# A change to a kernel

A Trainium2 kernel in raw Bass. Each change is traced through the code before it is run; then its result is given, and at the end why.

## The inputs

From the reference program:

~~~python
D_MODEL = 1024
BATCH = 1
SEQ = 1024
DEPTH = 1
DEC_BATCH = 8
DEC_SEQ = 1
PAST_LEN = 1024
PAGE_SIZE = 128
ATTN_HEADS = 16
ATTN_KV_HEADS = 4
HEAD_DIM = 64
ATTN_GROUP = ATTN_HEADS // ATTN_KV_HEADS
WINDOW = 128
ATTN_BLOCK = WINDOW
REL_BUCKETS = 32
REL_MAX_DIST = 128
RWKV_HEAD = 64
RWKV_HEADS = D_MODEL // RWKV_HEAD
RWKV_DIM = RWKV_HEADS * RWKV_HEAD
LORA_W = 64
LORA_A = 64
LORA_G = 128
RWKV_IN = 3 * RWKV_DIM + LORA_W + LORA_A + LORA_G
Q_DIM = ATTN_HEADS * HEAD_DIM
KV_DIM = ATTN_KV_HEADS * HEAD_DIM
IN_TOTAL = Q_DIM + 2 * KV_DIM + RWKV_IN + 2 * D_MODEL
PEER_HEADS = 8
N_KEYS = 128
N_EXPERTS = N_KEYS * N_KEYS
PEER_TOPK = 16
PEER_KEY_DIM = 128
PEER_HALF = PEER_KEY_DIM // 2
PEER_BLOCK = 128
LN_EPS = 1e-5
GN_EPS = 64e-5
DEEPNORM_ALPHA = (2.0 * DEPTH) ** 0.25
DEEPNORM_BETA = (8.0 * DEPTH) ** -0.25
kernel_name = "hybrid_swa_rwkv7_peer_step"
~~~

The reference program's inputs, by name, type and shape:

~~~text
x_prompt: float32 [1, 1024, 1024]
x_sample: float32 [8, 1, 1024]
cache_win_k: float32 [1, 8, 128, 4, 64]
cache_win_v: float32 [1, 8, 128, 4, 64]
state_wkv: float32 [1, 8, 16, 64, 64]
state_shift: float32 [1, 8, 3328]
rel_bias: float32 [32, 16]
w_in: float32 [1, 1024, 6912]
attn_sinks: float32 [1, 16]
w_branch_attn: float32 [1, 1024, 1024]
w_branch_rwkv: float32 [1, 1024, 1024]
w_out: float32 [1, 1024, 1024]
rwkv_mu: float32 [1, 3328]
rwkv_w0: float32 [1, 1024]
rwkv_w_up: float32 [1, 64, 1024]
rwkv_a0: float32 [1, 1024]
rwkv_a_up: float32 [1, 64, 1024]
rwkv_g_up: float32 [1, 128, 1024]
rwkv_k_k: float32 [1, 1024]
rwkv_k_a: float32 [1, 1024]
rwkv_r_k: float32 [1, 1024]
rwkv_lnx_g: float32 [1, 1024]
rwkv_lnx_b: float32 [1, 1024]
ln1_g: float32 [1, 1024]
ln1_b: float32 [1, 1024]
peer_q: float32 [1, 1024, 1024]
peer_keys: float32 [1, 8, 2, 128, 64]
peer_u: float32 [1, 16384, 1024]
peer_v: float32 [1, 16384, 1024]
ln2_g: float32 [1, 1024]
ln2_b: float32 [1, 1024]
~~~

## The kernel

This version passes the check below. Parts that the changes do not touch are left out, as marked.

~~~python
import math
from contextlib import ExitStack, contextmanager
import numpy as np
import concourse.bass as bass
from concourse import mybir
F32 = mybir.dt.float32
U32 = mybir.dt.uint32
ALU = mybir.AluOpType
ACT = mybir.ActivationFunctionType
AX_X = mybir.AxisListType.X
P = 128
DM = 1024
KT = DM // P
NP = 1024
NS = 8
NT = NP + NS
# ... lines 17 to 26 left out
ALPHA = 2.0 ** 0.25
# ... lines 28 to 33 left out
Q_PAIR_K, Q_PAIR_R, Q_PAIR_V = 0, 1, 2
(C_MUK, C_MUR, C_MUV, C_W0, C_A0, C_KK, C_KA, C_RK, C_LG, C_LB) = range(10)
# ... lines 36 to 38 left out
PH, NKEY, TOPK = 8, 128, 16
# ... lines 40 to 65 left out
class Steps:
    def __init__(self, *names):
        self.at = {n: i + 1 for i, n in enumerate(names)}
        self.n = len(names)
        assert len(self.at) == self.n
    def after(self, name, turn=0):
        return turn * self.n + self.at[name]
class Part:
    def __init__(self, tag, t0, n, dec):
# ... lines 75 to 79 left out
        self.ng = 1 if self.N <= 512 else 2
        self.gn = self.N // self.ng
# ... lines 82 to 84 left out
        self.xw = self.ng * self.gz
        self.zw = self.z0 + self.xw
        assert self.gn * self.ng == self.N and self.zw >= 1 + self.N
    def grouped(self, ap):
        return ap.rearrange("p (a b) -> p a b", a=self.ng)
# ... lines 90 to 101 left out
class Chooser:
    def __init__(self, nc, T, link, rows=P, heads=PH):
        self.V, self.dve, self.T, self.link, self.n = nc.vector, None, T, link, 0
        self.rows, self.heads, self.at_once = rows, heads, min(2, heads)
    def lnk(self, ins):
        self.n += 1
        ins.then_inc(self.link, 1)
        self.dve.wait_ge(self.link, self.n)
    def best16(self, src, copy, val, idx):
        V = self.V
# ... lines 112 to 116 left out
    def row(self, n):
        c, x = n // self.heads, n % self.heads
        T = self.T
        self.best16(T["scs"][:, c, x * NKEY:(x + 1) * NKEY], T["s2"][:, :], T["sv"][:, c, x, :], T["si"][:, c, x, :])
    def sums(self, out, v):
        o, V, over = 0, self.V, lambda n: [self.rows, self.heads, n]
# ... lines 123 to 129 left out
        V, sif, si, cidx = self.V, self.T["sif"], self.T["si"], self.T["cidx"]
# ... lines 131 to 139 left out
    def best(self, x):
        T = self.T
        self.best16(T["cand"][:, x, :], T["c2"][:, :], T["fv"][:, x, :], T["fi"][:, x, :])
    def expert_of(self, x):
        V, T, H = self.V, self.T, self.at_once
# ... lines 145 to 167 left out
        V, gs = self.V, self.T["gs"]
# ... lines 169 to 191 left out
    def dve(self, dve, n):
        pass
# ... lines 194 to 197 left out
class Rows:
    def __init__(self, nc, A, sb, sem, blocks, later, h_also, RING, HB, LAG_W, LAG_V, first=None, begun=0):
# ... lines 200 to 204 left out
        self.NG = SLOTS // 4
        self.NGT = len(blocks) * self.NG
# ... lines 207 to 215 left out
        self.S = {n: sem("w_" + n) for n in names}
# ... lines 217 to 249 left out
    def sp(self, sp, n):
        for g in range(self.sp_at, min(self.sp_at + n, self.TOTAL + 3)):
            b, x = g // self.NG, g % self.NG
# ... lines 253 to 264 left out
    def pool(self, pool, n):
        for g in range(self.pool_at, min(self.pool_at + n, self.NGT + self.LAG_V)):
            if g % self.NG == 0 and g < self.NGT and g // self.NG + self.c0:
                pool.wait_ge(self.S["idx_done"], g // self.NG + self.c0)
# ... lines 269 to 283 left out
    def act(self, act, n):
        S, dots = self.S, self.dots
        for g in range(self.act_at, min(self.act_at + n, self.TOTAL)):
            x = g - 1
            if 0 <= x < self.NGT:
                o = slice(4 * (x % self.NG), 4 * (x % self.NG) + 4)
                act.wait_ge(S["used"], self.u_at(4 * x + 3) + 1)
                act.activation(dots[:, o], dots[:, o], ACT.Gelu).then_inc(S["gelu_done"], 1)
            b, x = g // self.NG, g % self.NG
            if x == self.LAG_V and b:
                act.wait_ge(S["var"], b)
                act.activation(self.rs[:, :], self.rs[:, :], ACT.Sqrt).then_inc(S["std"], 1)
# ... lines 296 to 304 left out
    def begin_dve(self, dve):
        self.ch.dve = dve
        for x in range(self.begun, self.NG):
            self.choose(dve, 0, self.first, x)
    def dve(self, dve, n):
        self.ch.dve = dve
        for s in range(self.dve_at, min(self.dve_at + n, 8 * self.TOTAL)):
            g, x = s // 8, s % 8
            if x < 4 and g < self.NGT:
                self.dot(dve, 4 * g + x)
            if x == 3 and 0 <= g - self.LAG_W < self.NGT:
                self.weights(dve, g - self.LAG_W)
            if x >= 4 and 0 <= g - self.LAG_V < self.NGT:
                self.add(dve, 4 * (g - self.LAG_V) + x - 4)
            if x == 7:
                self.rest(dve, g // self.NG, g % self.NG)
        self.dve_at += n
    def mark(self, dve, ins, s, v):
        ins.then_inc(s, 1)
        dve.wait_ge(s, v)
    def dot(self, dve, n):
        b, q, s, V, ring = n // SLOTS, self.u_at(n), n % SLOTS, self.nc.vector, self.ring
# ... lines 327 to 331 left out
    def weights(self, dve, y):
        o = slice(4 * (y % self.NG), 4 * (y % self.NG) + 4)
        gate = self.A["sb_gate"][self.blocks[y // self.NG]]
# ... lines 335 to 337 left out
        b, q, s, V = n // SLOTS, self.v_at(n), n % SLOTS, self.nc.vector
# ... lines 339 to 349 left out
        V, lnk = self.nc.vector, self.ch.lnk
# ... lines 351 to 355 left out
        V, lnk = self.nc.vector, self.ch.lnk
# ... lines 357 to 360 left out
    def rest(self, dve, b, x):
        S, V = self.S, self.nc.vector
        if x == self.NG - 1 and b < len(self.blocks):
# ... lines 364 to 372 left out
        S, V = self.S, self.nc.vector
# ... lines 374 to 387 left out
def project_plain(nc, A, pt, bg, plan):
    with ExitStack() as ctx:
        xT, ident = A["sb_xT"], A["sb_ident"]
        NG, GN, N = pt.ng, pt.gn, pt.N
# ... lines 392 to 395 left out
        zp = [ctx.enter_context(nc.psum_tensor(pt.tag + f"pzp{j}", [P, NG, 512], F32)) for j in range(2)]
# ... lines 397 to 436 left out
        def _(pe):
# ... lines 438 to 447 left out
            for u in range(N_PLAIN):
# ... lines 449 to 452 left out
                for g in range(NG):
# ... lines 454 to 504 left out
                pool.dma_start(A["tab"], tab[:, :].unsqueeze(1).broadcast_to([NH, P, 3 * WIN])).then_inc(tab_out, 16)
                pool.wait_ge(tab_out, 16)
            bg.pool(pool, sum(plan["groups"](u) for u in range(N_PLAIN)))
        @block.vector
        def _(dve):
            if pt.first:
                nc.vector.memset(relb[REL_ROWS - 1:REL_ROWS, :], 1.0).then_inc(ones_done, 1)
            bg.begin_dve(dve)
            bg.dve(dve, 8 * sum(plan["groups"](u) for u in range(N_PLAIN)))
# ... lines 514 to 523 stand in the diff
    n, N, NG, GN, GZ, ZW, z0, NC = pt.n, pt.N, pt.ng, pt.gn, pt.gz, pt.zw, pt.z0, pt.NC
    NSP = len(pt.spans)
    N_LORA = (3 if pt.first else 0) + 2 + (6 if dec else 4) + (2 if pt.last else 0)
    NLAST = 3 * NPAIR + 2
    N_PRE = N_LORA + 4
    with ExitStack() as ctx:
        xT, ident, bd = A["sb_xT"], A["sb_ident"], A["sb_bd"]
        sb = lambda n, s: ctx.enter_context(nc.sbuf_tensor(pt.tag + n, s, F32))
        sem = ctx.enter_context(signals(nc, pt.tag))
# ... lines 533 to 541 left out
        fk, fr, fv = sb("q_fk", [P, N]), sb("q_fr", [P, N]), sb("q_fv", [P, N])
        kkr, sq, tw, ta = sb("q_kkr", [P, N]), sb("q_sq", [P, N]), sb("q_tw", [P, N]), sb("q_ta", [P, N])
        kk, kp = sb("q_kk", [P, N]), sb("q_kp", [P, N])
        rk = fk
        kka = ta
        lcum, lprev = sb("q_lcum", [P, n]), sb("q_lprev", [P, n])
        D, Dp, Di = lcum, lprev, sb("q_Di", [P, n])
        wdec = sb("q_wdec", [P, NS])
        dend = sb("q_dend", [P, NC])
        reset = sb("q_reset", [P, n])
        gate, bonus = sb("q_gate", [P, N]), sb("q_bonus", [P, N])
# ... lines 553 to 555 left out
        zp = [ctx.enter_context(nc.psum_tensor(pt.tag + f"qzp{j}", [P, NG, 512], F32)) for j in range(2)]
        tp = [ctx.enter_context(nc.psum_tensor(pt.tag + f"qtp{j}", [P, 512], F32)) for j in range(2)] if dec else None
        rb = ctx.enter_context(nc.psum_tensor(pt.tag + "qrb", [P, NG, 512], F32))
        sums = ctx.enter_context(nc.psum_tensor(pt.tag + "qsums", [P, 512], F32))
        norm = sb("q_norm", [P, 2 * len(runs)])
        whole = [(slice(0, P), slice(0, 2 * (N // P)))] + ([(slice(0, N % P), slice(2 * (N // P), 2 * len(runs)))] if N % P else [])
# ... lines 562 to 564 left out
        pe_done, act_done, dve_done = sem("q_pe_done"), sem("q_act_done"), sem("q_dve_done")
# ... lines 566 to 580 left out
        def _(sp):
# ... lines 582 to 591 left out
            def store(p):
                sp.wait_ge(act_done, AC.after("g", p))
                for here, there in pt.spans:
                    sp.dma_start(A["gate"][p, :, there], gate[:, here]).then_inc(g_out, 16)
                for name, i in (("alpha", R_ALPHA), ("beta", R_BETA), ("kappa", R_KAPPA), ("rho", R_RHO),
                                ("betae", R_BETAE), ("kappae", R_KAPPAE)):
                    sp.wait_ge(dve_done, DV.after(name, p))
                    sp.dma_start(A["rw"][p, i, :, tokens], out[i][:, :]).then_inc(rw_out[i], 16)
                    if name == "rho":
                        sp.wait_ge(dve_done, DV.after("dend", p))
                        sp.dma_start(A["dend"][p, :, pt.t0 // CL:pt.t0 // CL + NC], dend[:, :]).then_inc(d_out, 16)
                sp.wait_ge(dve_done, DV.after("v_f", p))
                sp.dma_start(A["rw"][p, R_V, :, tokens], fv[:, PROMPT]).then_inc(rw_out[R_V], 16)
                sp.wait_ge(bonus_done, p + 1)
                for here, there in pt.spans:
                    sp.dma_start(A["bonus"][p, :, there], bonus[:, here]).then_inc(b_out, 16)
            load_up(0)
            load(2, 0)
            for p in range(NPAIR):
                if p + 1 < NPAIR:
                    sp.wait_ge(k_psum, p + 1)
                    load(0, p + 1)
                    sp.wait_ge(pe_done, PE.after("g", p))
                    load_up(p + 1)
                    for q, name in ((1, "r"), (2, "v")):
                        sp.wait_ge(pe_done, PE.after(name, p))
                        load(q, p + 1)
                bg.sp(sp, fetched(p))
# ... lines 620 to 625 left out
        def _(pe):
            def project(q, s, done, between=None):
                for g in range(NG):
                    for k in range(KT):
                        mm = pe.matmul(zp[s][:, g, 0:GZ], w[q][:, k, :], xT[:, k, g * GZ:(g + 1) * GZ],
                                       start=(k == 0), stop=(k == KT - 1))
                    if between is not None and g == 0 < NG - 1:
                        between()
                mm.then_inc(done, 1)
                if between is not None and NG == 1:
                    between()
            def squares(p):
                pe.wait_ge(dve_done, DV.after("sq", p))
                for i, (o, m) in enumerate(runs):
                    mm = pe.matmul(sums[0:m, 2 * i:2 * i + 2], sq[:, o:o + m], bd[:, 0:P:HD], start=True, stop=True)
                mm.then_inc(pe_done, 1)
            def spread(p):
                pe.wait_ge(dve_done, DV.after("rinv", p))
                for i, (o, m) in enumerate(runs):
                    for h in range(2):
                        mm = pe.matmul(rb[h * HD:(h + 1) * HD, o // GN, o % GN:o % GN + m], norm[0:m, 2 * i + h:2 * i + h + 1].broadcast_to([m, HD]),
                                       ident[0:m, 0:m], start=True, stop=True)
                mm.then_inc(pe_done, 1)
            def small(s, lhsT, rhs):
                for g in range(NG):
                    mm = pe.matmul(zp[s][:, g, 0:GN], lhsT, rhs[:, g * GN:(g + 1) * GN], start=True, stop=True)
                mm.then_inc(pe_done, 1)
            project(Q_PAIR_K, 0, k_psum)
            pe.wait_ge(pre_act, 2)
            pe.wait_ge(pre_dve, N_PRE)
            for p in range(NPAIR):
                pe.wait_ge(up_in, 16 * p + 16)
                if p:
                    pe.wait_ge(bonus_done, p)
                small(1, up[0:HD, 0, :], lora[0][0:HD, :])
                pe.wait_ge(k_sbuf, p + 1)
                small(0, up[HD:P, 0, :], lora[0][HD:P, :])
                pe.wait_ge(act_done, AC.after("w", p))
                small(1, up[:, 1, :], lora[1][:, :])
# ... lines 665 to 675 stand in the diff
                    for q in range(3):
                        t = pe.transpose(tp[0][0:NS, q * P:(q + 1) * P], z[q][:, 1 + n:1 + N], ident[:, :])
                    t.then_inc(pe_done, 1)
                if p + 1 < NPAIR:
                    pe.wait_ge(w_in[0], 16 * p + 16)
                    project(Q_PAIR_K, 0, k_psum)
                elif pt.last:
                    pe.wait_ge(final_done, 3 * NPAIR)
                    pe.transpose(sums[0:NLAST, P:2 * P], final[:, :], ident[:, :]).then_inc(final_psum, 1)
                if dec:
                    pe.wait_ge(act_done, AC.after("raw_t", p))
                    pe.wait_ge(dve_done, DV.after("v_fs", p))
                    for i, src in enumerate((fr[:, DEC], wdec[:, :], kp[:, DEC], fv[:, DEC], kk[:, DEC], kka[:, DEC])):
# ... lines 689 to 691 left out
        def _(act):
# ... lines 693 to 696 left out
            def shift(q, p):
                at = {Q_PAIR_R: 0, Q_PAIR_K: 1, Q_PAIR_V: 2}[q] * NPAIR + p
# ... lines 699 to 701 left out
            def k_evac(p):
# ... lines 703 to 705 left out
                if p:
                    act.wait_ge(pe_done, PE.after("bonus", p - 1))
# ... lines 708 to 710 left out
            k_evac(0)
            for p in range(NPAIR):
                act.wait_ge(pe_done, PE.after("w", p))
                act.activation(pt.grouped(tw[:, :]), zp[1][:, :, 0:GN], ACT.Tanh, bias=hc[:, p, 0:1], scale=0.5).then_inc(act_done, 1)
                act.wait_ge(pe_done, PE.after("a", p))
                if p:
                    act.wait_ge(dve_done, DV.after("beta", p - 1))
                act.activation(pt.grouped(ta[:, :]), zp[0][:, :, 0:GN], ACT.Tanh, bias=hc[:, p, 1:2], scale=0.5).then_inc(act_done, 1)
                act.wait_ge(pe_done, PE.after("g", p))
# ... lines 720 to 725 stand in the diff
                if p:
                    act.wait_ge(dve_done, DV.after("rho", p - 1))
                    if dec:
                        act.wait_ge(pe_done, PE.after("dec_t", p - 1))
# ... lines 730 to 739 stand in the diff
                act.activation(Dp[:, :], lprev[:, :], ACT.Exp).then_inc(act_done, 1)
                if dec:
                    act.activation(wdec[:, :], tw[:, DEC], ACT.Exp).then_inc(act_done, 1)
                act.wait_ge(pe_done, PE.after("v", p))
                act.activation(of_z(2), zp[0][:, :, 0:GZ], ACT.Copy).then_inc(act_done, 1)
                act.wait_ge(act_done, AC.after("v", p))
                if p:
                    act.wait_ge(rw_out[R_V], 16 * p)
                    act.wait_ge(bonus_done, p)
# ... lines 749 to 751 left out
                if dec:
                    act.wait_ge(pe_done, PE.after("raw_t", p))
# ... lines 754 to 758 left out
                bg.act(act, fetched(p))
# ... lines 760 to 766 left out
        def _(dve):
            V = nc.vector
            steps = iter(range(1, N_PRE + 1))
            def pre(ins):
                ins.then_inc(pre_dve, 1)
# ... lines 772 to 792 left out
            for p in range(NPAIR):
                def do(name, ins):
                    ins.then_inc(dve_done, 1)
                    dve.wait_ge(dve_done, DV.after(name, p))
                def mixed(q, f, name, mu):
                    do(name + "_f", V.scalar_tensor_tensor(f[:, PROMPT], z[q][:, 0:n], of(mu), f[:, PROMPT], ALU.mult, ALU.add))
                    if dec:
                        do(name + "_fs", V.scalar_tensor_tensor(f[:, DEC], sh[:, 2 + 3 * p + q, :], of(mu), f[:, DEC], ALU.mult, ALU.add))
                of = lambda c: prm[:, p, c:c + 1]
                dve.wait_ge(k_scaled, p + 1)
                mixed(0, fk, "k", C_MUK)
                do("kkr", V.tensor_scalar(kkr[:, :], fk[:, :], of(C_KK), None, ALU.mult))
                do("sq", V.tensor_tensor(sq[:, :], kkr[:, :], kkr[:, :], ALU.mult))
                dve.wait_ge(act_done, AC.after("w", p))
                do("lw", V.tensor_scalar(tw[:, :], tw[:, :], -0.5 * DECAY_C, -0.5 * DECAY_C, ALU.mult, ALU.add))
                do("scan", V.tensor_tensor_scan(lcum[:, :], reset[:, :], tw[:, PROMPT], 0.0, ALU.mult, ALU.add))
                do("lprev", V.tensor_tensor(lprev[:, :], lcum[:, :], tw[:, PROMPT], ALU.subtract))
                dve.wait_ge(act_done, AC.after("a", p))
# ... lines 811 to 828 stand in the diff
                dve.wait_ge(act_done, AC.after("Dprev", p))
                if p:
                    for i in range(N_RW):
                        dve.wait_ge(rw_out[i], 16 * p)
                    dve.wait_ge(d_out, 16 * p)
                for name, i, x, d in (("alpha", R_ALPHA, kk, Dp), ("beta", R_BETA, kka, Di),
                                      ("kappa", R_KAPPA, kp, Di), ("rho", R_RHO, fr, D)):
                    do(name, V.tensor_tensor(out[i][:, :], x[:, PROMPT], d[:, :], ALU.mult))
                do("dend", V.tensor_copy(dend[:, :], D[:, CL - 1:n:CL]))
                for name, i, x in (("betae", R_BETAE, R_BETA), ("kappae", R_KAPPAE, R_KAPPA)):
                    do(name, V.tensor_tensor(chunks(out[i][:, :]), chunks(out[x][:, :]), each(dend[:, :]), ALU.mult))
                dve.wait_ge(act_done, AC.after("v_s", p))
                mixed(2, fv, "v", C_MUV)
                if p:
                    dve.wait_ge(b_out, 16 * NSP * p)
                dve.wait_ge(pe_done, PE.after("bonus", p))
                V.tensor_tensor(pt.grouped(bonus[:, :]), zp[1][:, :, 0:GN], pt.grouped(fv[:, :]), ALU.mult).then_inc(bonus_done, 1)
                bg.dve(dve, 4 * fetched(p))
                if dec:
                    dve.wait_ge(pe_done, PE.after("dec_t", p))
# ... lines 849 to 853 left out
        def _(pool):
            for p in range(NPAIR):
                if dec:
                    pool.wait_ge(act_done, AC.after("raw_t", p))
                    pool.dma_start(A["zn"][:, T_PAIR + 3 * p:T_PAIR + 3 * p + 3, :],
                                   rawn[:, :].rearrange("b (q f) -> b q f", q=3)).then_inc(raw_out, 16)
                    pool.wait_ge(dve_done, DV.after("dec_t1", p))
# ... lines 861 to 863 left out
                bg.pool(pool, fetched(p))
# ... lines 865 to 889 left out
def scan_pairs(nc, A, pt, bg, plan, side):
    LEVELS = 5
    n, NC, final = pt.n, pt.NC, pt.last
    NY = pt.ng
    MID = NC // NY
    HT = n // NY
    prep = [("ab", "D"), ("abT", "D"), ("akT", "D")]
    fill = {1: "vn", 2: "bn", 3: "kn", 4: "an", 5: "rbT"}
    for l in range(1, LEVELS + 1):
# ... lines 899 to 901 left out
        prep += [(fill[l], "D" if fill[l] == "rbT" else "A"), (f"X{l}", "D")]
    prep += [("rkT", "D"), ("Z", "A"), ("GT", "A"), ("H", "A")]
    order = [x for x, _ in prep]
    on_act = dict((x, e == "A") for x, e in prep)
    slot_of = {x: i % 2 for i, x in enumerate(order)}
# ... lines 907 to 915 left out
    PP, PC = Steps(*order), Steps(*chain)
    PT_ = Steps(*[f"{x}{g}" for g in range(NY) for x in ("mean", "var", "rb")])
    AP, AC = Steps(*[x for x in order if on_act[x]]), Steps(*[f"Y{g}" for g in range(NY)], *(["fin"] if final else []))
    AT = Steps(*[f"std{g}" for g in range(NY)])
    DP = Steps("ab", "abT", "X0", "akT", "X1", "X2", "X3", "X4", "rbT", "X5", "rkT")
    DC = Steps(*[f"{x}{c}" for c in range(NC) for x in "us"])
    DT = Steps(*[f"{x}{g}" for g in range(NY) for x in ("yc", "sqy", "tv", "ri", "yn", "ya", "yb")])
    TAIL1 = {1: ("mean",), 2: ("var",), 3: ("ri",), 4: ("rb",), 5: ("scale",), 6: ("gate",)} if NC > 6 else {1: ("mean",), 2: ("var",), 3: ("ri", "rb", "scale", "gate")}
    TAIL0 = {MID + 1: ("mean",), MID + 2: ("var",), MID + 3: ("ri",), MID + 4: ("rb",), MID + 5: ("scale", "gate")} if NY == 2 else {}
    assert max(TAIL1) < NC and (NY == 1 or max(TAIL0) < NC)
    with ExitStack() as ctx:
# ... lines 927 to 935 left out
        gate, bonus = (A["tiles"]["scs"][:, i, 0:n] for i in range(2))
# ... lines 937 to 942 left out
        rbT, vn, bn, kn, GT, H = ([part(i), sb(f"r_{x}1", [P, n])] for i, x in enumerate(("rbT", "vn", "bn", "kn", "GT", "H")))
# ... lines 944 to 948 left out
        norm = sb("r_norm", [P, 2 * HT // P])
# ... lines 950 to 979 left out
        def _(sp):
# ... lines 981 to 988 left out
            def load_gb(p):
                sp.dma_start(gate[:, :], A["gate"][p, :, tokens]).then_inc(gb_in, 16)
                sp.dma_start(bonus[:, :], A["bonus"][p, :, tokens]).then_inc(gb_in, 16)
# ... lines 992 to 1026 left out
        def _(pe):
            def need(p, *names):
                for done, S in ((act_prep, AP), (dve_prep, DP), (act_chain, AC), (dve_chain, DC), (dve_tail, DT)):
# ... lines 1030 to 1067 left out
            def tail(step, g, p):
# ... lines 1069 to 1080 left out
                if step == "rb":
                    need(p, f"ri{g}")
                    for i in range(HT // P):
                        for h in range(2):
                            mm = pe.matmul(tps[half(h), i * P:(i + 1) * P], norm[:, 2 * i + h:2 * i + h + 1].broadcast_to([P, HD]),
                                           ident[:, :], start=True, stop=True)
                    mm.then_inc(pe_tail, 1)
            def turn(p, j, more):
                if p:
                    pe.wait_ge(act_chain, AC.n * p)
# ... lines 1091 to 1136 left out
            for i, (src, at, t) in enumerate(turned):
# ... lines 1138 to 1140 left out
            tail("rb", NY - 1, NPAIR - 1)
        @block.scalar
        def _(act):
# ... lines 1144 to 1157 left out
            def tail(step, g, p):
                if step == "var":
                    act.wait_ge(dve_tail, DT.after(f"tv{g}", p))
                    act.activation(norm[:, :], norm[:, :], ACT.Sqrt).then_inc(act_tail, 1)
            def turn(p, j, more):
# ... lines 1163 to 1176 left out
                if final:
# ... lines 1178 to 1181 left out
                    act.wait_ge(act_chain, AC.after("fin", p))
# ... lines 1183 to 1203 left out
        def _(dve):
            V = nc.vector
            mask = lambda i: masks[:, i, :].unsqueeze(1).broadcast_to([P, NC, CL])
            def done(sem_, S, name, p, ins):
                ins.then_inc(sem_, 1)
# ... lines 1209 to 1223 left out
            def tail(step, g, p):
                do = lambda name, ins: done(dve_tail, DT, f"{name}{g}", p, ins)
# ... lines 1226 to 1230 left out
                if step == "var":
                    dve.wait_ge(pe_tail, PT_.after(f"var{g}", p))
                    do("tv", V.tensor_scalar(norm[:, :], sums, 1.0 / HD, GN_EPS, ALU.mult, ALU.add))
                if step == "ri":
                    dve.wait_ge(act_tail, AT.after(f"std{g}", p))
                    do("ri", V.reciprocal(norm[:, :], norm[:, :]))
                if step == "scale":
                    dve.wait_ge(prm_in, 16)
                    dve.wait_ge(gb_in, 32 * (p + 1))
                    dve.wait_ge(pe_tail, PT_.after(f"rb{g}", p))
                    do("yn", V.scalar_tensor_tensor(y, y, of_pair(C_LG), tps[:, 0:HT], ALU.mult, ALU.mult))
                    do("ya", V.scalar_tensor_tensor(y, y, of_pair(C_LB), bonus[:, tok(g)], ALU.add, ALU.add))
# ... lines 1243 to 1287 left out
def attend(nc, A, pt, bg, plan, side):
# ... lines 1289 to 1300 left out
    PE = Steps(*staged(("sc",), ("pt", "pv"), ("at",)))
    DV = Steps(*staged(("s1_", "s2_", "mx", "ms", "nm", "sd"), ("den", "rec", "on"), ()))
# ... lines 1303 to 1310 left out
    AC = Steps(*ac)
    with ExitStack() as ctx:
# ... lines 1313 to 1332 left out
        pe_done, act_done, dve_done = sem("a_pe_done"), sem("a_act_done"), sem("a_dve_done")
# ... lines 1334 to 1336 left out
        def _(sp):
# ... lines 1338 to 1347 left out
            for j in range(NBL):
                if j >= NBUF:
                    sp.wait_ge(pe_done, PE.after(f"sc{UNITS * (j - NBUF + 1) - 1}"))
# ... lines 1351 to 1356 left out
        def _(pe):
            pe.wait_ge(pre_dve, N_PRE)
            for s in range(STEPS_ + 2):
                if s < STEPS_:
# ... lines 1361 to 1363 left out
                    if s >= 2:
                        pe.wait_ge(dve_done, DV.after(f"s2_{s - 2}"))
# ... lines 1366 to 1372 left out
                if 0 <= m < STEPS_:
                    j, u = m // UNITS, m % UNITS
                    pe.wait_ge(act_done, AC.after(f"e{UN - 1}_{m}"))
                    if m:
                        pe.wait_ge(act_done, AC.after(f"cp{m - 1}"))
# ... lines 1378 to 1381 left out
                    pe.wait_ge(act_done, AC.after(f"cp{m}"))
                    if m >= 1:
                        pe.wait_ge(dve_done, DV.after(f"on{m - 1}"))
# ... lines 1385 to 1392 left out
                if m >= 0:
                    pe.wait_ge(dve_done, DV.after(f"on{m}"))
                    if m >= 1:
                        pe.wait_ge(act_done, AC.after(f"ac{m - 1}"))
# ... lines 1397 to 1400 left out
        def _(act):
            for s in range(STEPS_ + 2):
                m = s - 1
                if 0 <= m < STEPS_:
                    act.wait_ge(pe_done, PE.after(f"pt{m}"))
                    if m >= 2:
                        act.wait_ge(pe_done, PE.after(f"pv{m - 2}"))
                    act.activation(PTs[m % 2][:, :, :, :], ptp[:, :, :, :], ACT.Copy).then_inc(act_done, 1)
                if s < STEPS_:
                    act.wait_ge(dve_done, DV.after(f"sd{s}"))
# ... lines 1411 to 1415 left out
                if m >= 0:
                    j, u = m // UNITS, m % UNITS
                    act.wait_ge(pe_done, PE.after(f"at{m}"))
# ... lines 1419 to 1424 left out
        def _(dve):
# ... lines 1426 to 1431 left out
            def do(name, ins):
                ins.then_inc(dve_done, 1)
                dve.wait_ge(dve_done, DV.after(name))
            for s in range(STEPS_ + 1):
                if s < STEPS_:
                    j, u = s // UNITS, s % UNITS
                    hs = slice(u * UN, (u + 1) * UN)
                    dve.wait_ge(pe_done, PE.after(f"sc{s}"))
                    if s >= 2:
                        dve.wait_ge(pe_done, PE.after(f"pt{s - 2}"))
# ... lines 1442 to 1450 left out
                if 0 <= m:
                    dve.wait_ge(act_done, AC.after(f"es{m}"))
                    do(f"den{m}", V.tensor_tensor(den[:, m, :], sums[:, m, :], es[:, m, :], ALU.add))
                    do(f"rec{m}", V.reciprocal(den[:, m, :], den[:, m, :]))
                    dve.wait_ge(pe_done, PE.after(f"pv{m}"))
                    if m >= 2:
                        dve.wait_ge(pe_done, PE.after(f"at{m - 2}"))
# ... lines 1458 to 1464 left out
def merge(nc, A, pt, bg, plan, side):
    N, NG, GN, NSP = pt.N, pt.ng, pt.gn, len(pt.spans)
    with ExitStack() as ctx:
# ... lines 1468 to 1475 left out
        ps = [ctx.enter_context(nc.psum_tensor(pt.tag + f"m_ps{x}", [P, NG, 512], F32)) for x in range(2)]
# ... lines 1477 to 1483 left out
        def _(sp):
# ... lines 1485 to 1488 left out
            for i in range(KT):
                j, r = i % 2, i // 2
                for x, name in enumerate(("wba_tiles", "wbr_tiles")):
# ... lines 1492 to 1497 left out
                for x, t in enumerate((T_GA, T_GB)):
# ... lines 1499 to 1514 left out
        def _(pe):
            side.turned(pe, by_pair)
            for i in range(KT):
                j, r = i % 2, i // 2
                for x in range(2):
# ... lines 1520 to 1525 left out
                    for c in range(NG):
# ... lines 1527 to 1582 left out
    def dve(self, dve, p):
        pass
# ... lines 1585 to 1596 left out
class Decode:
    R_, W_, K_, V_, KK_, KKA_ = range(6)
    BH, J = NS * NH, WIN + 1
    def __init__(self, nc, A, pt, ctx, sem):
        self.nc, self.A, self.pt, self.ident = nc, A, pt, A["sb_ident"]
        sb = lambda n, s: ctx.enter_context(nc.sbuf_tensor("d_" + n, s, F32))
        BH, J = self.BH, self.J
        self.DV = Steps("ones", "sink8", "sT0", "sT1", "qk", "self", "s_own", "s_raw", "s", "mx", "ms", "nm", "sd", "den", "rec", "p", "ov",
                        "mu", "mun", "yc", "y2", "var", "tv", "ri", "yn", "b0", "b1", "b2", "b3")
        self.PL = Steps("t0", "h32", "h16", "h8", "h4", "h2", "h1", "Sw", "t1", "S1", "t2", "S2", "t3", "y32", "y16", "y8", "y4", "y2", "y1")
        self.PE = Steps("bias", "sc", "tp", "pT", "o", "yT")
        self.AC = Steps("p", "es", "pT", "oT", "std", "aT")
# ... lines 1609 to 1611 left out
        self.kc, self.vc, self.S = sb("kc", [P, NS, 2, WIN]), sb("vc", [P, NS, NKV * HD]), sb("S", [P, HD, HD])
# ... lines 1613 to 1621 left out
        self.gate, self.bonus = sb("gate", [P, NPAIR, NS]), sb("bonus", [P, NPAIR, NS])
        names = "att_in own_in rwkv_in y_out y_in caches_out kc_in vc_in S_in prm_in pe_done act_done dve_done pool_done".split()
# ... lines 1624 to 1630 left out
    def do(self, dve, name, ins):
        ins.then_inc(self.Q["dve_done"], 1)
        dve.wait_ge(self.Q["dve_done"], self.DV.after(name))
    def loads(self, act):
        A, Q = self.A, self.Q
        act.dma_start(self.S[:, :, :].rearrange("p v k -> p (v k)"), A["state"]).then_inc(Q["S_in"], 16)
        act.dma_start(self.vec[:, :, :], A["decn"].rearrange("b p h q d -> (b p h) q d")).then_inc(Q["rwkv_in"], 16)
    def sp(self, sp):
# ... lines 1639 to 1652 left out
        for d, s_ in ((self.prm[:, :, :], A["prm"]), (self.gate[:, :, :], A["gate"][:, :, NP:].rearrange("t p b -> p t b")),
                      (self.bonus[:, :, :], A["bonus"][:, :, NP:].rearrange("t p b -> p t b"))):
            sp.dma_start(d, s_).then_inc(Q["prm_in"], 16)
    def pool(self, pool):
        A, Q, zn, G, PL = self.A, self.Q, self.A["zn"], self.nc.gpsimd, self.PL
        S, tmp, vec, sa = self.S, self.tmp, self.vec, self.sa
        over_v = lambda n: vec[:, n, :].unsqueeze(1).broadcast_to([P, HD, HD])
        over_k = lambda ap: ap.unsqueeze(2).broadcast_to([P, HD, HD])
        def do(name, ins):
            ins.then_inc(Q["pool_done"], 1)
            pool.wait_ge(Q["pool_done"], PL.after(name))
# ... lines 1664 to 1684 left out
        for n, q in enumerate((Q_PAIR_R, Q_PAIR_K, Q_PAIR_V)):
# ... lines 1686 to 1689 left out
    def pe(self, pe, p, c):
        Q, DV, AC, ident = self.Q, self.DV, self.AC, self.ident
# ... lines 1692 to 1696 left out
        if (1, 1) <= (p, c) <= (2, 0):
            first = 2 * (c - 1) if c else 6
            for b in range(first, first + 2):
                for g in range(2):
                    for h, o in enumerate(halves):
# ... lines 1702 to 1705 left out
        if (p, c) == (3, 0):
            pe.wait_ge(Q["dve_done"], DV.after("sT1"))
            pe.transpose(self.tp, self.sT[:, :], ident[:, :]).then_inc(done, 1)
        if (p, c) == (5, 0):
            pe.wait_ge(Q["dve_done"], DV.after("ov"))
            pe.transpose(self.pp, self.s[:, 0:WIN], ident[:, :]).then_inc(done, 1)
        if p == 6:
            if c == 0:
                pe.wait_ge(Q["act_done"], AC.after("pT"))
                pe.wait_ge(Q["vc_in"], 16)
                by_head = ident[:, :].rearrange("p (b t h) -> p h t b", b=NS, t=KT, h=2)
                for h, o in enumerate(halves):
                    pe.matmul(self.op[o, :].rearrange("p (t b) -> p t b", b=NS), self.vn[:, :], by_head[:, h], start=True, stop=False)
            for b in range(2 * c, 2 * c + 2):
                for g in range(2):
                    for h, o in enumerate(halves):
# ... lines 1722 to 1729 left out
    def act(self, act, p):
        Q, DV, PE, AC = self.Q, self.DV, self.PE, self.AC
        done = Q["act_done"]
        if p == 3:
            act.wait_ge(Q["dve_done"], DV.after("sd"))
            act.activation(self.s[:, :], self.s[:, :], ACT.Exp, bias=self.nm, scale=HD ** -0.5, accum_out=self.sums).then_inc(done, 1)
            act.activation(self.es, self.sd, ACT.Exp).then_inc(done, 1)
        if p == 5:
            act.wait_ge(Q["pe_done"], PE.after("pT"))
            act.activation(self.pT[:, :], self.pp, ACT.Copy).then_inc(done, 1)
        if p == 6:
            act.wait_ge(Q["pe_done"], PE.after("o"))
            act.activation(self.oT[:, :, :], self.op.rearrange("p (t b) -> p t b", b=NS), ACT.Copy).then_inc(done, 1)
            act.wait_ge(Q["dve_done"], DV.after("tv"))
            act.activation(self.var, self.var, ACT.Sqrt).then_inc(done, 1)
    def dve(self, dve, p):
        Q, V, do, small, s = self.Q, self.nc.vector, self.do, self.small, self.s
        if p == 2:
            dve.wait_ge(Q["att_in"], 16 * 4)
            do(dve, "ones", V.memset(small[:, :], 0.0))
            do(dve, "sink8", V.tensor_scalar(self.sink8[:, :], self.sinks[:, :], HD ** 0.5, None, ALU.mult))
            dve.wait_ge(Q["pe_done"], self.PE.after("sc"))
            for h in range(2):
                do(dve, f"sT{h}", V.tensor_copy(self.sT[:, h:self.BH:2], self.sc[h]))
            dve.wait_ge(Q["own_in"], 16 * self.N_OWN)
            do(dve, "qk", V.tensor_tensor(self.qn[:, :], self.qn[:, :], self.kn[:, :], ALU.mult))
            do(dve, "self", V.tensor_reduce(self.own, self.qn[:, :], AX_X, ALU.add))
        if p == 3:
            dve.wait_ge(Q["pe_done"], self.PE.after("tp"))
            do(dve, "s_own", V.tensor_copy(s[:, WIN:self.J], self.own))
            do(dve, "s_raw", V.tensor_copy(s[:, 0:WIN], self.tp))
            do(dve, "s", V.tensor_tensor(s[:, :], s[:, :], self.bp, ALU.add))
            do(dve, "mx", V.tensor_reduce(self.mx, s[:, :], AX_X, ALU.max))
            do(dve, "ms", V.tensor_tensor(self.ms, self.mx, self.sink8[:, :], ALU.max))
            do(dve, "nm", V.tensor_scalar(self.nm, self.ms, -(HD ** -0.5), None, ALU.mult))
            do(dve, "sd", V.tensor_tensor(self.sd, self.sinks[:, :], self.nm, ALU.add))
        if p == 4:
            dve.wait_ge(Q["act_done"], self.AC.after("es"))
            do(dve, "den", V.tensor_tensor(self.den, self.sums, self.es, ALU.add))
            do(dve, "rec", V.reciprocal(self.den, self.den))
            do(dve, "p", V.tensor_scalar(s[:, :], s[:, :], self.den, None, ALU.mult))
            do(dve, "ov", V.tensor_scalar(self.vn[:, :], self.vn[:, :], s[:, WIN:self.J], None, ALU.mult))
        if p == 6:
            self.moments(dve)
        if p == 7:
            self.scaled(dve)
    def place(self, act, aT):
        act.wait_ge(self.Q["act_done"], self.AC.after("oT"))
        act.activation(aT[:, :, self.pt.n:], self.oT[:, :, :], ACT.Copy).then_inc(self.Q["act_done"], 1)
    def moments(self, dve):
        Q, V, do, y, mu, var = self.Q, self.nc.vector, self.do, self.y, self.mu, self.var
# ... lines 1781 to 1787 left out
    def scaled(self, dve):
        V, y = self.nc.vector, self.y
        dve.wait_ge(self.Q["act_done"], self.AC.after("std"))
        self.do(dve, "ri", V.reciprocal(self.var, self.var))
        self.do(dve, "yn", V.tensor_scalar(y[:, :], y[:, :], self.var, None, ALU.mult))
    def turn_back(self, sp):
        Q = self.Q
        sp.wait_ge(Q["dve_done"], self.DV.after("yn"))
# ... lines 1796 to 1803 left out
    def placed(self, pe):
        pe.wait_ge(self.Q["dve_done"], self.DV.after("b3"))
    def finish(self, dve, by_pair, to):
        V, prm, do = self.nc.vector, self.prm, self.do
        per = lambda c: prm[:, :, c:c + 1].broadcast_to([P, NPAIR, NS])
        dve.wait_ge(self.Q["prm_in"], 48)
        dve.wait_ge(self.Q["pe_done"], self.PE.after("yT"))
        do(dve, "b0", V.tensor_tensor(to, by_pair[:, 0:NPAIR * NS].rearrange("p (t b) -> p t b", b=NS), per(C_LG), ALU.mult))
        do(dve, "b1", V.tensor_tensor(to, to, per(C_LB), ALU.add))
        do(dve, "b2", V.tensor_tensor(to, to, self.bonus[:, :, :], ALU.add))
        do(dve, "b3", V.tensor_tensor(to, to, self.gate[:, :, :], ALU.mult))
def fronts(nc, A, tag, blocks, picks, strewn, scat, ahead, last, last_q, few=False, begun=None, dec_rows=False):
# ... lines 1816 to 1821 left out
    with ExitStack() as ctx:
# ... lines 1823 to 1835 left out
        T = A["tiles"]
# ... lines 1837 to 1848 left out
        names = ("const_in iota_in ln_in mixed h0_done var_done std_done h_done hT_psum hT_done q_psum q_done sc_psum "
                 "sc_done sc_out ahead_in sc_in scs_read fv_done fe_done idx_done idx_psum byslot_done away_done one_done two_done g_psum g_done link "
                 "d_dot d_gelu d_w d_sum d_y d_var d_std d_done d_ln_in d_h_in d_out few_fv few_fe few_done few_out few_in few_read begun_in strewn_done strewn_out").split()
        S = {n: sem("f_" + n) for n in names}
# ... lines 1853 to 1872 left out
        def _(sp):
            def load(i):
                if i >= 2:
                    sp.wait_ge(S["mixed"], i - 1)
# ... lines 1877 to 1944 left out
            sp.wait_ge(S["mixed"], NF)
# ... lines 1946 to 1951 left out
        def _(pe):
            def mix(i, c):
# ... lines 1954 to 1960 left out
                if c:
                    mm.then_inc(S["mixed"], 1)
# ... lines 1963 to 2000 left out
            def scatter(k, q):
                n = TURNS * k + q
                if q == 0:
# ... lines 2004 to 2008 left out
                    for i, src in enumerate((ij[:, 0, :], ij[:, 1, :], gate_d[:, :, :].rearrange("p a b -> p (a b)"))):
# ... lines 2010 to 2066 left out
        def _(act):
            def deviation(i):
                act.wait_ge(S["var_done"], i + 1)
                act.activation(rs[:, :], rs[:, :], ACT.Sqrt).then_inc(S["std_done"], 1)
# ... lines 2071 to 2093 left out
            def weigh(k, q):
# ... lines 2095 to 2103 left out
                for t, c, to in tokens[PER - BY_ACT:]:
                    ins = act.activation(to, T["iota"][:, 0:NKEY], ACT.Abs, bias=byslot[:, 1, c:c + 1], scale=-1.0)
                ins.then_inc(S["away_done"], 1)
# ... lines 2107 to 2110 left out
                for t, c, to in tokens[PER - BY_ACT:]:
                    ins = act.activation(to, to, ACT.Relu, bias=byslot[:, 2, c:c + 1], scale=byslot[:, 3, c:c + 1])
                ins.then_inc(S["two_done"], 1)
# ... lines 2114 to 2156 left out
            for k in range(NSC):
                if k:
                    deviation(UP + k)
                for q in range(TURNS):
# ... lines 2161 to 2163 left out
                    if dec_rows and k == 0 and q == 9:
                        act.wait_ge(S["d_var"], 1)
                        act.activation(d_rs[0:NS, :], d_rs[0:NS, :], ACT.Sqrt).then_inc(S["d_std"], 1)
# ... lines 2167 to 2173 left out
        def _(dve):
# ... lines 2175 to 2178 left out
            def mark(ins, s, v):
                ins.then_inc(s, 1)
                dve.wait_ge(s, v)
            def norm(i):
                hi = h[i % 2]
                dve.wait_ge(S["mixed"], i + 1)
# ... lines 2185 to 2251 left out
            def token_outputs():
                dve.wait_ge(S["d_h_in"], 16)
                dve.wait_ge(S["d_sum"], 1)
                for x in range(2):
                    o = slice(x * 512, (x + 1) * 512)
                    ins = V.scalar_tensor_tensor(d_y[:, o], d_y[:, o], ALPHA, gps[x][0:NS, :], ALU.mult, ALU.add)
                mark(ins, S["d_y"], 1)
# ... lines 2259 to 2269 left out
            norm(0)
# ... lines 2271 to 2274 left out
            if not picks:
                for i in range(1, NF):
                    norm(i)
            else:
                for x in range(32):
                    if x == 6:
                        norm(1)
                    if dec_rows and 2 <= x < 2 * (NS - 2) and x % 2 == 0:
                        token_dot(2 + x // 2)
                    if x == 16:
                        norm(2)
                    if dec_rows and x == 20:
                        token_weights()
                    if x == 26:
                        norm(3)
                    choose(0, x)
                for x in range(32):
                    if dec_rows and x == 8:
                        token_outputs()
                    if x == 20:
                        norm(4)
# ... lines 2296 to 2321 left out
            for k in range(NSC):
                if k:
                    norm(UP + k)
# ... lines 2325 to 2331 left out
def experts(nc, A):
    RING = 10
    PERC = len(FETCHED_2) * SLOTS // 4 // NCH
    with ExitStack() as ctx:
# ... lines 2336 to 2347 left out
        rows = Rows(nc, A, sb, sem, FETCHED_2, FETCHED_2[1:] + [None], [], RING, 2, 2, 3)
# ... lines 2349 to 2351 left out
        S = {n: sem("x_" + n) for n in names}
# ... lines 2353 to 2358 left out
        before = lambda e: 1 if e % 2 and e // 2 < PERC else 0
        behind = lambda k: len(range(CH // 2 + k, PERC, ND))
        assert sum(before(e) for e in range(CH)) + sum(behind(k) for k in range(ND)) == PERC
        @block.sync
        def _(sp):
# ... lines 2364 to 2377 left out
            for c in range(NCH):
# ... lines 2379 to 2390 left out
                if c == NCH - 3:
                    for k, b in enumerate(DENSE):
                        sp.dma_start(acc[:, k, :], A["h"][b]).then_inc(S["acc_in"], 16)
            for k, b in enumerate(DENSE):
# ... lines 2395 to 2431 left out
        def _(act):
            def moments(k):
# ... lines 2434 to 2442 left out
                act.activation(rs3[:, one], ss3[:, one], ACT.Sqrt, bias=eps[:, :], scale=1.0 / DM).then_inc(S["std3"], 1)
# ... lines 2444 to 2459 left out
        def _(dve):
# ... lines 2461 to 2463 left out
            def mark(ins, s, v):
                ins.then_inc(s, 1)
# ... lines 2466 to 2490 left out
def program(nc, A, phases=99):
# ... lines 2492 to 2519 left out
    def mixed(pt, bg, plan, c4, side):
        with ExitStack() as c3:
            held = lambda n, s: c3.enter_context(nc.sbuf_tensor(pt.tag + n, s, F32))
            with ExitStack() as c2:
                A["sb_powers"] = c2.enter_context(nc.sbuf_tensor(pt.tag + "c_powers", [P, 4 * pt.n], F32, side="right"))
                nv = (pt.NB + 1) * NKV * HD
                assert nv + NKV * HD <= 4 * pt.n
                A["sb_vnat"] = A["sb_powers"][:, 0:nv].rearrange("p (a b) -> p a b", a=pt.NB + 1)
                A["sb_knat"] = A["sb_powers"][:, nv:nv + NKV * HD]
                A["sb_kept"] = c2.enter_context(nc.sbuf_tensor(pt.tag + "c_kept", [P, A["n_kept"]], F32, side="right"))
                scan_pairs(nc, A, pt, bg, plan, side)
                A["sb_bT"] = held("c_bT", [P, KT, pt.N])
                A["sb_m_w"] = held("m_w00", [P, KT, P])
                attend(nc, A, pt, bg, plan, side)
            A["sb_wo"] = c4.enter_context(nc.sbuf_tensor(pt.tag + "c_wo", [P, KT, DM], F32, side="right"))
            merge(nc, A, pt, bg, plan, side)
# ... lines 2536 to 2576 left out
def layouts(x):
# ... lines 2578 to 2585 left out
    cols = [h * HD + i for h in heads for i in range(HD)]
# ... lines 2587 to 2591 left out
    cols = np.array(cols + [r0 + c for c in pair])
# ... lines 2593 to 2611 left out
    for pt in PARTS:
        cols = list(range(pt.x0, pt.t0 + pt.n)) + (list(range(NP, NT)) if pt.dec else [])
# ... lines 2614 to 2669 left out
~~~

## The check

Each version is built for the chip and then run in the instruction-level simulator with its race detector on. The run must end, and the outputs must be finite and agree with the reference within bounds. A version can fail by a data race, a semaphore race, a deadlock, NaN or inf, wrong values, a read of memory that it has not written, or a refusal by the build. The simulator fills memory that was never written with NaN and refuses most reads of bytes that still belong to an earlier tile. The race detector takes semaphore waits and drains, with what follows from them, as order. Queue order serves between TensorE's matmuls and transposes, except in the row-tile case below; on another engine it does not order a compute instruction's write after an earlier compute instruction's read, whatever the distance. It also counts as data races, when nothing orders them, two engines on one PSUM bank and 32-partition quadrant, reads included; two matmuls from different row tiles of one tiling mode into one bank and quadrant; and two Pool instructions in which different Q7 cores both read or both write the same 16 partitions, the cores being counted from each operand's start partition. A wait on an engine's compute instruction covers its earlier compute instructions. Most reads of SBUF or PSUM bytes last written under another tensor's name are refused, padding included.

## Change 1, to the kernel above

~~~diff
--- before.py
+++ after.py
@@ -514,10 +514,10 @@
 def project_pairs(nc, A, pt, bg, plan):
     dec = pt.dec
     only = lambda *names: names if dec else ()
-    PE = Steps("w", "a", "g", *(("ss", "r", "rb", "v") if pt.ng > 1 else ("r", "ss", "v", "rb")), "bonus", *only("raw_t", "dec_t"))
-    AC = Steps("w", "a", "g", "r", "r_s", "norm", "Dinv", "D", "Dprev", *only("wdec"), "v", "v_s", *only("raw_t"))
+    PE = Steps("w", "a", "g", "ss", "r", *(("rb", "v") if pt.ng > 1 else ("v", "rb")), "bonus", *only("raw_t", "dec_t"))
+    AC = Steps("w", "a", "g", "norm", "r", "r_s", "Dinv", "D", "Dprev", *only("wdec"), "v", "v_s", *only("raw_t"))
     DV = Steps("k_f", *only("k_fs"), "kkr", "sq", "lw", "scan", "lprev", "a", "ka1", "kp",
-               "ssm", "r_f", *only("r_fs"), "rk", "rinv", "kk", "kka",
+               "ssm", "rinv", "r_f", *only("r_fs"), "rk", "kk", "kka",
                "alpha", "beta", "kappa", "rho", "dend", "betae", "kappae", "v_f", *only("v_fs"), *only("dec_t0", "dec_t1"))
     runs = [(o, min(P, pt.N - o)) for o in range(0, pt.N, P)]
     fetched = plan["pair"]
@@ -665,11 +665,14 @@
                 if p:
                     pe.wait_ge(w_in[1], 16 * p)
                 pe.wait_ge(act_done, AC.after("a", p))
-                project(Q_PAIR_R, 0, pe_done, lambda: squares(p))
+                if NG == 1:
+                    squares(p)
+                project(Q_PAIR_R, 0, pe_done, None if NG == 1 else lambda: squares(p))
                 pe.wait_ge(w_in[2], 16 * p + 16)
                 pe.wait_ge(act_done, AC.after("r", p))
                 project(Q_PAIR_V, 0, pe_done, lambda: spread(p))
                 pe.wait_ge(act_done, AC.after("g", p))
+                pe.wait_ge(dve_done, DV.after("rk", p))
                 small(1, bd[:, :], rk[:, :])
                 pe.wait_ge(act_done, AC.after("v", p))
                 if dec:
@@ -720,6 +723,10 @@
                 if p:
                     act.wait_ge(g_out, 16 * NSP * p)
                 act.activation(pt.grouped(gate[:, :]), zp[1][:, :, 0:GN], ACT.Copy).then_inc(act_done, 1)
+                act.wait_ge(dve_done, DV.after("ssm", p))
+                for i, (rows, cols) in enumerate(whole):
+                    ins = act.activation(norm[rows, cols], norm[rows, cols], ACT.Sqrt)
+                ins.then_inc(act_done, 1)
                 act.wait_ge(pe_done, PE.after("r", p))
                 act.activation(of_z(1), zp[0][:, :, 0:GZ], ACT.Copy).then_inc(act_done, 1)
                 act.wait_ge(act_done, AC.after("r", p))
@@ -730,10 +737,6 @@
                 own(1, fr, p, C_MUR).then_inc(act_done, 1)
                 if pt.last:
                     shift(Q_PAIR_R, p)
-                act.wait_ge(dve_done, DV.after("ssm", p))
-                for i, (rows, cols) in enumerate(whole):
-                    ins = act.activation(norm[rows, cols], norm[rows, cols], ACT.Sqrt)
-                ins.then_inc(act_done, 1)
                 act.activation(Di[:, :], lcum[:, :], ACT.Exp, scale=-1.0).then_inc(act_done, 1)
                 act.wait_ge(act_done, AC.after("Dinv", p))
                 act.activation(D[:, :], lcum[:, :], ACT.Exp).then_inc(act_done, 1)
@@ -811,18 +814,18 @@
                 do("a", V.tensor_scalar(ta[:, :], ta[:, :], 0.5, 0.5, ALU.mult, ALU.add))
                 do("ka1", V.tensor_scalar(kp[:, :], ta[:, :], -1.0, of(C_KA), ALU.add, ALU.mult))
                 do("kp", V.scalar_tensor_tensor(kp[:, :], kp[:, :], 1.0, fk[:, :], ALU.add, ALU.mult))
-                bg.dve(dve, 4 * fetched(p))
                 dve.wait_ge(pe_done, PE.after("ss", p))
                 for rows, cols in whole:
                     ins = V.tensor_scalar(norm[rows, cols], sums[rows, cols], 1e-24, None, ALU.max)
                 do("ssm", ins)
-                dve.wait_ge(act_done, AC.after("r_s", p))
-                mixed(1, fr, "r", C_MUR)
-                do("rk", V.scalar_tensor_tensor(rk[:, :], kp[:, :], of(C_RK), fr[:, :], ALU.mult, ALU.mult))
+                bg.dve(dve, 4 * fetched(p))
                 dve.wait_ge(act_done, AC.after("norm", p))
                 for rows, cols in whole:
                     ins = V.reciprocal(norm[rows, cols], norm[rows, cols])
                 do("rinv", ins)
+                dve.wait_ge(act_done, AC.after("r_s", p))
+                mixed(1, fr, "r", C_MUR)
+                do("rk", V.scalar_tensor_tensor(rk[:, :], kp[:, :], of(C_RK), fr[:, :], ALU.mult, ALU.mult))
                 dve.wait_ge(pe_done, PE.after("rb", p))
                 do("kk", V.tensor_tensor(pt.grouped(kk[:, :]), pt.grouped(kkr[:, :]), rb[:, :, 0:GN], ALU.mult))
                 do("kka", V.tensor_tensor(kka[:, :], kk[:, :], ta[:, :], ALU.mult))
~~~

### Trace

1. Hunks in order.
 - Step lists: PE becomes w,a,g,ss,r,(rb,v | v,rb),bonus. AC puts "norm" before "r". DV puts "rinv" after "ssm".
 - PE: with NG=1, `squares(p)` (bank `sums`) runs before project R into zp[0]. A wait on "rk" is added before the bonus matmul into zp[1].
 - ACT: the `norm` Sqrt and its "ssm" wait move ahead of the "r" evacuation, and the old copy goes.
 - DVE: ssm runs before the first `bg.dve`, rinv before r_f and rk.

2. Do issue orders match the lists? PE with NG=2: `between` fires at g=0, so ss then r, and in V rb then v. PE with NG=1: ss by direct call, r with `None`; then V increments v and the later `between()` gives rb. ACT: w, a, g, norm, r, r_s, Dinv, D, Dprev. `norm` increments once, on the last `ins`. DVE: kp, ssm, rinv, r_f(, r_fs), rk, kk. With dec the name r_fs sits between r_f and rk in both. Every visible threshold is computed from these lists, so the counts agree.

3. Can the new order cycle at p=0? PE ss waits act "a" and dve "sq". DVE passes sq, then act w and a, then kp, then waits ss. ACT after g waits ssm. PE ss needs nothing of ACT beyond "a", so ss, ssm, norm, rinv follow. ACT "r" needs PE r, which follows ss without needing norm. PE V waits act r; spread waits rinv; both are reachable. DVE rk needs r_s, which needs PE r and stands behind norm on ACT. PE's rk wait therefore ends without the bonus result, while kk waits rb, issued before it. No cycle.

4. Middle trip, p=3, with background work. DVE now reaches ss(3) before its first half of `bg.dve`. Does PE need SP work behind that half? PE waits w_in[1] >= 48; that load is issued in SP trip 2, before `bg.sp(sp, fetched(2))`, behind background work of trips 0 and 1. DVE has finished both halves of trips 0 to 2. ACT "w"(3), already required by lw, stands behind `bg.act` of trip 2, so that dependence is old. g_out >= 48*NSP gates act g(3) and norm, but those are awaited after the first half, as r_s was. At p=7 nothing more is needed; the final transpose waits `final_done` and follows act v, hence ssm, so the `sums` bank has been read.

5. Is `norm` safe in place? DVE ssm writes, ACT waits ssm, DVE waits norm, PE waits rinv. Each wait covers both `whole` pieces, since a wait on an engine's compute instruction covers its earlier compute instructions. Next trip's ssm write against PE's read in spread: DVE waited rb(p) before kk(p). Next trip's squares into `sums` wait sq(p+1), which is later than the ssm(p) read. Spread(p+1) into rb waits rinv(p+1), later than the kk(p) read, so the bank has one engine at a time.

6. What did the old rinv wait carry? It once covered rk, because rinv came after rk. Now rk comes after rinv, so spread no longer protects `small(1, bd[:, :], rk[:, :])`. `pe.wait_ge(dve_done, DV.after("rk", p))` restores that. rk aliases fk: DVE's kp read of fk is earlier on DVE with `do` waits, and the next k_evac waits PE bonus, now after rk. zp[1] is free because act g is waited.

7. What did the old ssm wait carry for ACT? Dinv reads lcum and D overwrites it, with Dprev over lprev. scan and lprev precede ssm on DVE, and ACT still waits ssm earlier in the same trip, so both RAW and WAR hold. Di, against beta and kappa of p-1, is guarded by the retained rho(p-1) wait, printed before own(1, ...). fr has the same rho wait plus dec_t. z[1] is written by "r" before the rho wait; the ta write already waited beta(p-1), which lies after r_f(p-1). That order survives.

8. zp[0]: R waits act a; V waits act r; the next K follows act v. With NG=1, moving squares changes no access there. `sq` is overwritten in the next trip only after ssm waited ss. The squares contract over all 128 partitions as before and alone use `sums`, so no new row-tile meeting arises in that bank. The m-row spread keeps its place after or between V groups, on bank rb. w[1] is reloaded only after PE "r".

9. Operands are unchanged in shape, and no allocation is added: Sqrt and reciprocal on SBUF, max reading PSUM on DVE. Sqrt now comes between Tanh and Exp; the Trainium skill (ScalarE: Activation LUTs) says the compiler places the table loads, so values are untouched. The arithmetic of each result is the same. Lines 749-751, 754-758 and 620-625 are left out; they are not judged.

10. Weighing: no fault found. The riskiest access is PE reading rk for the bonus once rinv precedes rk, closed by the added `DV.after("rk", p)` wait. Next is ACT's lcum read, closed by the moved ssm wait. The forecast is a pass.

Verdict before the run: it passes the check (chance of passing: 93 in 100).

### Result

The version passed the check. It also gave the right result on a Trainium2 chip.

## Why change 1 passed

A near version failed with a data race:

~~~text
RaceCondition: Single-core race (core 0)
READ(e_q_fk) without proper synchronization with prior op WRITE(e_q_fk) which is DVE instruction #33, but this READ is only synchronized with DVE instructions through #30.
[cut]
~~~

From that version to this one:

~~~diff
--- before.py
+++ after.py
@@ -673,4 +673,5 @@
                 project(Q_PAIR_V, 0, pe_done, lambda: spread(p))
                 pe.wait_ge(act_done, AC.after("g", p))
+                pe.wait_ge(dve_done, DV.after("rk", p))
                 small(1, bd[:, :], rk[:, :])
                 pe.wait_ge(act_done, AC.after("v", p))
~~~

The fragile place is the bonus matmul `small(1, bd[:, :], rk[:, :])`. Its operand is `rk = fk`, so `rk` is written under the name q_fk. In the kernel before, DV listed "rk" ahead of "rinv". `spread(p)`, issued by PE before the bonus matmul, waits `DV.after("rinv", p)`, and that wait also covered the write of `rk`. The change moves "rinv" ahead of "r_f" and "rk", so that wait now stops short of the write. PE's `AC.after("r", p)` and `AC.after("g", p)` waits do not reach "rk" either. The added `pe.wait_ge(dve_done, DV.after("rk", p))` orders the read.

The near version lacks exactly this line. Its message names a READ of e_q_fk, synchronized through DVE #30, against a write at #33. With dec set, "rinv", "r_f", "r_fs", "rk" are four consecutive DVE steps, which fits #30 as the last reciprocal and #33 as the `rk` write. The message does not name the reader, but the one line that repairs it is a PE wait directly before the bonus matmul, which reads `rk`. The deciding rule comes from the code and the message: a semaphore wait covers only instructions up to its threshold, and the threshold was moved earlier. The other moved pieces keep their own waits: ACT still waits "ssm" before it overwrites `lcum`, and PE's `spread` still waits "rinv".

The trace in hindsight. Step 6 decided it: it saw that the old "rinv" wait had carried `rk` and that the new "rk" wait replaces it. The near version's message confirms that reasoning. Step 8 is false in "alone use `sums`": in the last part, `pe.transpose(sums[0:NLAST, P:2 * P], final[:, :], ident[:, :])` writes that tensor too. Step 4 had already placed that transpose after the `ssm` read, so the outcome stands. The passing run settles for this build the possible cycle of steps 3 and 4, and the ACT lines left out in step 9. The chip result also came out right.

To carry over. When a producer step such as "rinv" is moved ahead of another on the same engine, list every later read that relied on its wait to cover the other step's write, aliases such as `rk = fk` included, and look for a wait of its own.
